# A change to a kernel

A Trainium2 kernel in raw Bass. Each change is traced through the code before it is run; then its result is given, and at the end why.

## The inputs

From the reference program:

~~~python
D_MODEL = 1024
BATCH = 1
SEQ = 128
DEPTH = 4
DEC_BATCH = 1
DEC_SEQ = 128
PAST_LEN = 128
GRID_W = 64
N_MIXERS = 3
N_DN = (DEPTH + 2) // 3
N_SC = (DEPTH + 1) // 3
N_NA = DEPTH // 3
N_DENSE = (DEPTH + 1) // 2
N_MOE = DEPTH // 2
DN_DK = 128
DN_DV = 128
DN_HEADS = D_MODEL // DN_DK
DN_CONV = 3
DN_CHUNK = 64
SC_CONV = 3
NA_HD = 64
NA_HEADS = D_MODEL // NA_HD
WIN_H = 8
WIN_W = 16
NA_QB = WIN_W
NA_KB = 2 * WIN_W
D_FF = 2816
N_EXPERTS = 8
TOP_K = 2
D_FF_EXPERT = 1408
EPS = 1e-6
NEG_INF = -1e30
kernel_name = "hybrid_diffusion_trunk_step"
~~~

The reference program's inputs, by name, type and shape:

~~~text
x_prompt: float32 [1, 128, 1024]
x_sample: float32 [1, 128, 1024]
state_dn: float32 [1, 2, 2, 8, 128, 128]
cache_na_k: float32 [1, 1, 16, 128, 64]
cache_na_v: float32 [1, 1, 16, 128, 64]
c: float32 [1, 1024]
c_ctx: float32 [1024]
ada_w: float32 [4, 1024, 6144]
ada_b: float32 [4, 6144]
norm_mix: float32 [4, 1024]
norm_ffn: float32 [4, 1024]
dn_w_in: float32 [2, 1024, 4096]
dn_w_ab: float32 [2, 1024, 32]
dn_conv: float32 [2, 3, 3072]
dn_a_log: float32 [2, 2, 8]
dn_dt_bias: float32 [2, 2, 8]
dn_norm: float32 [2, 128]
dn_w_out: float32 [2, 1024, 1024]
sc_w_in: float32 [1, 1024, 3072]
sc_conv: float32 [1, 3, 1024]
sc_w_out: float32 [1, 1024, 1024]
na_w_qkv: float32 [1, 1024, 3072]
na_q_norm: float32 [1, 64]
na_k_norm: float32 [1, 64]
na_rpb: float32 [1, 16, 15, 31]
na_w_out: float32 [1, 1024, 1024]
ff_w_gu: float32 [2, 1024, 5632]
ff_w_down: float32 [2, 2816, 1024]
moe_router: float32 [2, 1024, 8]
moe_w_gu: float32 [2, 8, 1024, 2816]
moe_w_down: float32 [2, 8, 1408, 1024]
~~~

## The kernel

This version passes the check below. Parts that the changes do not touch are left out, as marked.

~~~python
from contextlib import ExitStack
import numpy as np
import concourse.bass as bass
from concourse import mybir
ALU = mybir.AluOpType
ACT = mybir.ActivationFunctionType
AX = mybir.AxisListType
F32 = mybir.dt.float32
P = 128
DM = 1024
KC = DM // P
T = 128
# ... lines 13 to 22 left out
SLOTS = 11
# ... lines 24 to 26 left out
HB = 64
CAP, SMALL_CAP, BLK, GW, DW = 96, 64, 32, 384, 256
STEPS, QUARTER = 3, 256
# ... lines 30 to 37 left out
C_ID, C_ONE, C_TF, C_TB, C_BLK, C_NAM, C_IDC, C_LEV = 0, 128, 256, 384, 512, 640, 768, 832
# ... lines 39 to 87 left out
class Plan:
    def __init__(self):
        self.first, self.slot, self.before, self.arrived = [], [], [], []
        self.scratch, self.scratch_before, self.moe_slot, self.moe_before = {}, {}, {}, {}
        self.ada = {}
        holder, landed, ptr, held, k = [None] * SLOTS, [0] * SLOTS, 0, [], 0
# ... lines 94 to 133 left out
def trunk(nc, a, outs):
    y_p, y_s, new_dn, new_k, new_v = outs
    with ExitStack() as ctx:
# ... lines 137 to 155 left out
        ps = ctx.enter_context(nc.psum_tensor("ps", [P, 8, 512], F32))
        y_rows = nc.dram_tensor("y_rows", (RND * P, DM), F32, kind="Internal").ap()
        rpad = nc.dram_tensor("rpb_rows", (NH * 3, GRID_W * 127), F32, kind="Internal").ap()
        ident = cst[:, C_ID:C_ID + P]
# ... lines 160 to 192 left out
        xg = wk(2048, KC, P)
        ma_s, ma_T, mg_s = wk(3072, STEPS, GW), wk(4480, STEPS, GW), wk(5888, GW)
# ... lines 195 to 229 left out
        p_pro, p_ss, p_gu, p_ab, p_at = (sem("p_" + n) for n in ("pro", "ss", "gu", "ab", "at"))
# ... lines 231 to 235 left out
        d_chain, d_pro, d_x, d_h, d_prod, d_act, d_mix, d_conv, d_l2, d_vt, d_kt, d_ct = (
# ... lines 237 to 242 left out
        a_chain, a_pro, a_sq, a_rs, a_h, a_pj, a_sl, a_silu, a_l2sq, a_l2n, a_l2r, a_gate = (
# ... lines 244 to 248 left out
        moe = {n: sem(f"m_{n}") for n in
             ("p_gu", "p_tr", "p_dn", "p_ga", "p_ht", "p_rt", "p_yt", "p_gd", "p_td",
              "a_silu", "a_at", "a_y", "a_xg", "a_ht", "a_lg", "a_lo", "a_sd", "a_td",
              "d_act", "d_y", "d_g", "d_xg", "d_ht", "d_sel", "d_np", "d_lg", "d_idx", "d_yt", "d_ad", "y_out", "o_all", "o_but",
# ... lines 253 to 265 left out
        NA_ACC = 7
        NA_PANELS = [2, 2, 2, 2, 0, 3, 3, 2, 0, 0]
        NA_DONE, NA_TURN = (3, 7), (4, 8)
        assert sum(NA_PANELS) == NA_GATES
        SMALL = {0: 48, 1: 64, 3: 112}
        FFN0 = {0: 0, 2: 22}
        FB = [0, 1, 7]
        GU_FREE = {0: 1, 1: 2, 4: 3, 5: 4, 2: 5, 3: 6, 6: 5, 7: 6}
# ... lines 274 to 279 stand in the diff
        def nth(hd, k, per):
            return 2 * per * (hd // 2) + 2 * k + hd % 2 + 1
        def head(l, j, p):
            h = 2 * j + p
            return h, 2 * (j % 2) + p, H * DN_LAYERS.index(l) + h, (2, 6)[j % 2] + p, 4 + p
        def ps4(b):
            return ps[:, b, :].rearrange("p (c n) -> p c n", c=4)
        def sv(i, *dims):
# ... lines 288 to 307 left out
        def ROWS512(l, core=False):
# ... lines 309 to 323 left out
        def _(sp):
            sp.dma_start(cst[:, 0:C_TF], a["consts"][:, 0:C_TF]).then_inc(consts_in, 16)
            sp.dma_start(xtok[:, 0, :], a["x_prompt"][0]).then_inc(x_in, 16)
            sp.dma_start(xtok[:, 1, :], a["x_sample"][0]).then_inc(x_in, 16)
            done = [0]
# ... lines 329 to 332 left out
            def free(kind, m):
                if kind == "moe":
                    if m in GU_FREE:
                        sp.wait_ge(moe["p_gu"], done[0] * 6 + (GU_FREE[m] - 6))
                    else:
                        sp.wait_ge(moe["p_dn"], done[0] * 4 + (DN_FREE[m] - 4))
                elif kind == "unit":
                    sp.wait_ge(unit_done, m + 1)
                elif m == 1:
                    sp.wait_ge(a_mix, KC)
                    sp.wait_ge(kv_out, 32)
                else:
                    sp.wait_ge(d_mix, 4 if m == 0 else 12)
                    for out in state_out:
                        sp.wait_ge(out, 64 if m == 0 else 128)
# ... lines 348 to 352 left out
            def rows(i):
# ... lines 354 to 358 left out
            def ffn_unit(s, landed, gate, up, down):
                g = ring[:, s, 0:KC * P].rearrange("p (k n) -> p k n", k=KC)
                v = ring[:, s, KC * P:2 * KC * P].rearrange("p (k n) -> p k n", k=KC)
                sp.dma_start(g, gate).then_inc(landed, 16)
                sp.dma_start(v, up).then_inc(landed, 16)
                sp.dma_start(ring[:, s, 2 * KC * P:SLOT], down).then_inc(landed, 16)
            for l in range(DEPTH):
# ... lines 366 to 369 left out
                for name, i in sequence(l):
                    if (l, name, i) == (0, "in", 0):
                        sp.dma_start(cst[:, C_TF:NCONST], a["consts"][:, C_TF:NCONST]).then_inc(consts_in, 16)
                    if name == "ada":
                        rows(i)
# ... lines 375 to 387 left out
                def expert(e, j):
                    gu, dn = a["moe_w_gu"][l // 2], a["moe_w_down"][l // 2]
                    e, x = bass.ds(e, 1), PLAN.moe_slot[l][j]
                    def columns(c, width):
                        sp.dma_start(ring[:, x, 0:KC * width].rearrange("p (k n) -> p k n", k=KC),
                                     gu[e, :, c:c + width].rearrange("e (k p) n -> p (e k) n", p=P)).then_inc(moe_in[j], 16)
                    def down(c, n, at):
                        sp.dma_start(ring[:, x, at:at + n * DM].rearrange("p (c n) -> p c n", c=n),
                                     dn[e, c * P:(c + n) * P, :].rearrange("e (c p) n -> p (e c) n", p=P)) \
                            .then_inc(moe_in[j], 16)
                    if j in GATE:
                        columns(GW * GATE.index(j), GW)
                    elif j in UP:
                        columns(DFE + GW * UP.index(j), GW)
                    elif j in (GATE_D, UP_D):
                        columns((DFE if j == UP_D else 0) + 3 * GW, DW)
                        down(j - GATE_D, 1, KC * DW)
                    else:
                        down(3 * j - 22, 3, 0)
                if l % 2 == 0:
# ... lines 408 to 410 left out
                    with sp.Fori(1, DFF // DFE) as it:
                        for j in range(SLOTS):
                            sp.wait_ge(unit_done, it * SLOTS + (n0 + j - SLOTS + 1))
                            dense(it, j)
                else:
                    for j in range(SLOTS):
                        if PLAN.moe_before[l][j]:
                            free(*PLAN.moe_before[l][j])
                        expert(0, j)
                    sp.wait_ge(moe["d_np"], l // 2 + 1)
                    n_last = sp.value_load(rounds[0:1, 0:1], min_val=1, max_val=1 + EXTRA)
                    n_more = sp.snap(n_last + (NARROW - 1))
                    with sp.Fori(0, n_more) as r:
                        e = sp.value_load(order_e[0:1, bass.ds(r + 1, 1)], min_val=0, max_val=NE - 1)
# ... lines 425 to 432 stand in the diff
                    done[0] = sp.snap(done[0] + n_more + 1)
            sp.wait_ge(d_fin, 2)
            sp.dma_start(y_p[0], xtok[:, 0, :]).then_inc(y_out, 16)
            sp.wait_ge(d_fin, 4)
            sp.dma_start(y_s[0], xtok[:, 1, :]).then_inc(y_out, 16)
            sp.wait_ge(y_out, 32)
        @block.gpsimd
        def _(po):
            def rows(k, r0, src):
                po.dma_start(prow[r0:r0 + src.shape[0], k, 0:src.shape[1]], src).then_inc(par_in, 16)
            for l in range(DEPTH):
                rows(l, 0, a["ada_b"][l].rearrange("(n p) -> n p", p=P))
                rows(l, 48, a["norm_mix"][l].rearrange("(n p) -> n p", p=P))
                rows(l, 56, a["norm_ffn"][l].rearrange("(n p) -> n p", p=P))
            for l in DN_LAYERS:
                for j in range(3):
                    rows(4 + l, 24 * j, a["dn_conv"][l // 3, j].rearrange("(n p) -> n p", p=P))
                rows(4 + l, 72, a["dn_norm"][l // 3:l // 3 + 1])
            for j in range(3):
                rows(5, 8 * j, a["sc_conv"][0, j].rearrange("(n p) -> n p", p=P))
            for half in range(2):
                for r, nm in enumerate(("na_q_norm", "na_k_norm")):
# ... lines 455 to 474 left out
            done = [0]
            def experts(l):
                i, q0 = l // 2, done[0]
                po.wait_ge(moe["d_np"], i + 1)
                n_last = po.value_load(rounds[0:1, 0:1], min_val=1, max_val=1 + EXTRA)
                done[0] = po.snap(q0 + n_last + NARROW)
                def fetch(dst, x, landed):
                    for g in range(2):
                        po.indirect_dma_start(dst[:, g, :], None, y_rows,
                                              bass.IndirectOffsetOnAxis(ap=rows_at[:, g, x:x + 1], axis=0)) \
                            .then_inc(landed[g], 16)
                po.wait_ge(moe["y_out"], done[0] * 64)
# ... lines 487 to 491 left out
                po.wait_ge(moe["y_out"], done[0] * 64 + 64)
# ... lines 493 to 536 left out
        def _(pe):
            def mm(out, lhsT, rhs, start=True, stop=True, **kw):
                return pe.matmul(out, lhsT, rhs, start=start, stop=stop, **kw)
# ... lines 540 to 551 left out
            pe.transpose(ps[:, 1, 0:16], prow[0:16, 8, :], ident[0:16, 0:16]).then_inc(p_pro, 1)
# ... lines 553 to 605 left out
            def deltanet(l):
# ... lines 607 to 640 left out
                halves = {13: (1,), 14: (4,), 15: (7,)}
# ... lines 642 to 717 left out
                    def f(h, w, hd, X, Y):
                        pe.wait_ge(a_ut, nth(hd, lev - 1, LEV))
                        for c, r in blocks():
                            ins = mm(ps[r, X, HB * c:HB * c + HB], AT(l, w)[r, c, r], UT(l, w)[r, 0, c, :])
                        ins.then_inc(p_w, 1)
                    return f
                def s_ut(lev):
                    def f(h, w, hd, X, Y):
                        pe.wait_ge(d_m, nth(hd, lev - 1, LEV - 1))
                        last = lev == LEV - 1
                        if not last:
                            for c, r in blocks():
                                mm(utps(Y, 0, c, r), UT(l, w)[r, 1, c, :], MW(l, w)[r, c, :], False, False,
                                   skip_group_check=True)
                        for c, r in blocks():
                            ins = mm(utps(Y, 1, c, r), MW(l, w)[r, c, :], UT(l, w)[r, 1, c, :], False, last,
                                     skip_group_check=True)
                        ins.then_inc(p_ut, 1)
                    return f
                def s_y(h, w, hd, X, Y):
                    pe.wait_ge(a_ut, nth(hd, LEV - 1, LEV))
                    pe.wait_ge(d_r0, hd + 1)
                    for c, r in blocks():
                        v = vtok[:, h, 0, :] if c % 2 == 0 else R0(l, w)[:, c // 2, :]
                        ins = mm(ps[r, X, c * P:(c + 1) * P], UT(l, w)[r, 1, c, :], v[r, :], c == 0, False,
                                 skip_group_check=True)
                    ins.then_inc(p_y, 1)
                lo, hi = slice(0, HB), slice(HB, P)
# ... lines 746 to 758 left out
                def s_tz(h, w, hd, X, Y):
                    pe.wait_ge(a_z, hd + 1)
                    for c, src, dst in half:
                        ins = mm(ps[dst, X, c * P:(c + 1) * P], UT(l, w)[dst, 1, c, :], TT(l, w)[dst, c, :], False,
                                 True, skip_group_check=True)
# ... lines 764 to 832 left out
            def attention(l):
# ... lines 834 to 888 left out
                def values(j):
# ... lines 890 to 894 left out
                    for hh in range(2):
                        r, h = slice(64 * hh, 64 * hh + 64), 2 * j + hh
                        c = slice(h * HD, (h + 1) * HD)
# ... lines 898 to 901 left out
                for x in range(KC + 2):
# ... lines 903 to 906 left out
                    for _ in range(NA_PANELS[x]):
# ... lines 908 to 914 left out
            done = [0]
            def experts(l):
                s, i, q0 = 2 * l + 1, l // 2, done[0]
                mm(ps[:, 1, 0:P], ones, tri[0])
                pe.wait_ge(small_in, SMALL[l] + (16 if l == 3 else 0))
                for k in range(KC):
                    pe.wait_ge(d_h, 8 * s + k + 1)
                    pe.wait_ge(a_h, 8 * s + k + 1)
                    for g in range(2):
                        ins = mm(ps[:, 2, 8 * g:8 * g + 8], hT[:, k, g * P:(g + 1) * P], rout[:, k, :],
                                 k == 0 and g == 0, k == KC - 1, skip_group_check=True)
                ins.then_inc(moe["p_rt"], 1)
                for m in range(4):
                    for c in range(4):
                        g, k = m // 2, 4 * (m % 2) + c
                        ins = pe.transpose(ps[:, 4 + m, c * P:(c + 1) * P], hT[:, k, g * P:(g + 1) * P], ident)
# ... lines 931 to 933 left out
                mm(ps[:, 3, 0:16], tri[0], sv(SEL, 16), True, False, skip_group_check=True)
                mm(ps[:, 3, 8:16], ones, sel[:, 0, :], False, True, skip_group_check=True).then_inc(moe["p_rt"], 1)
# ... lines 936 to 943 left out
                    ins.then_inc(moe["p_ga"], 1)
                def weights(j, width):
                    return ring[:, PLAN.moe_slot[l][j], 0:KC * width].rearrange("p (k n) -> p k n", k=KC)
                def down_rows(c):
                    j, at = (GATE_D + c, KC * DW) if c < 2 else (8 + (c - 2) // 3, (c - 2) % 3 * DM)
                    return ring[:, PLAN.moe_slot[l][j], at:at + DM]
                def landed(q, j):
                    pe.wait_ge(moe_in[j], q * (32 if j in (GATE_D, UP_D) else 16)
# ... lines 952 to 966 stand in the diff
                        pe.wait_ge(moe["a_xg"], q + (i + 1))
                        pe.wait_ge(moe["d_xg"], q + (i + 1))
                    if s == 2:
                        pe.wait_ge(moe["d_act"], q * 3 + 1)
                    columns(q, s, GATE[s], GATE_D, PG[s])
                    columns(q, s, UP[s], UP_D, PU[s])
                def turn(q, s):
# ... lines 974 to 983 stand in the diff
                    if s == 0 and not first:
                        pe.wait_ge(moe["a_y"], q)
                        pe.wait_ge(moe["d_y"], q)
                    for j in {0: (8,), 1: (9,), 2: (10,), 3: ()}[s]:
                        landed(q, j)
# ... lines 989 to 1054 stand in the diff
                    for k in range(KC):
                        ins = mm(ps[:, bank, at:at + width], xg[:, k, :], w[:, k, :], k == 0, k == KC - 1)
                    return ins
                def gate_up_wide(q, s):
                    if s == 0:
                        pe.wait_ge(moe["a_xg"], q + (i + 1))
                        pe.wait_ge(moe["d_xg"], q + (i + 1))
                    if s == 2:
                        pe.wait_ge(moe["d_act"], q * 3 + 1)
                    whole(q, GATE[s], PG[s], 0, GW).then_inc(moe["p_gu"], 1)
                    whole(q, UP[s], PU[s], 0, GW).then_inc(moe["p_gu"], 1)
                def turn_wide(q, s):
                    pe.wait_ge(moe["d_act"], q * 3 + (s + 1))
                    if s > 0:
                        pe.wait_ge(moe["a_at"], q * 3 + s)
                    if s == 2:
                        pe.wait_ge(moe["a_td"], q - (7 * i + 6))
                    for c in range(3):
                        ins = pe.transpose(ps[:, 6, c * P:(c + 1) * P], ma_s[:, s, c * P:(c + 1) * P], ident)
                    ins.then_inc(moe["p_tr"], 1)
                def turn_last(q):
                    pe.wait_ge(moe["d_ad"], q - (7 * i + 6))
                    pe.wait_ge(moe["a_at"], q * 3 + 2)
                    for c in range(2):
                        ins = pe.transpose(ps[:, 6, c * P:(c + 1) * P], ma_sd[:, c * P:(c + 1) * P], ident)
                    ins.then_inc(moe["p_td"], 1)
                def down_wide(q, s):
                    if s < 3:
                        pe.wait_ge(moe["a_at"], q * 3 + (s + 1))
# ... lines 1084 to 1088 left out
                    for j in {0: (8,), 1: (9,), 2: (10,), 3: ()}[s]:
                        landed(q, j)
                    for c in range(3 * s, min(3 * s + 3, 11)):
                        w = down_rows(c)
                        lhsT = ma_T[:, s, P * (c % 3):P * (c % 3 + 1)] if s < 3 else ma_Td[:, P * (c - 9):P * (c - 8)]
                        for x in range(2):
                            ins = mm(ps[:, 4 + x, :], lhsT, w[:, 512 * x:512 * x + 512], c == 0, c == 10)
                    ins.then_inc(moe["p_dn"], 1)
                def wide(q):
# ... lines 1098 to 1101 left out
                    whole(q, GATE_D, 7, 0, DW)
                    whole(q, UP_D, 7, DW, DW).then_inc(moe["p_gd"], 1)
# ... lines 1104 to 1141 left out
                pe.wait_ge(moe["a_xg"], done[0] + (i + 1))
                pe.wait_ge(moe["d_xg"], done[0] + (i + 1))
# ... lines 1144 to 1150 left out
            def ffn(l):
                n0, c0 = PLAN.first[l]["ffn"], FFN0[l]
                revs = DFF // DFE
                def gate_up(it, j, first):
                    n = n0 + j
                    pe.wait_ge(slot_in[PLAN.slot[n]], it * 48 + PLAN.arrived[n])
                    if not first or j >= 3:
                        pe.wait_ge(d_act, it * SLOTS + (c0 + j - last_in(j) + 1))
# ... lines 1159 to 1166 left out
                    ins.then_inc(p_gu, 1)
                def down(it, j, start=False, stop=False):
                    pe.wait_ge(d_act, it * SLOTS + (c0 + j + 1))
# ... lines 1170 to 1208 left out
        def _(act):
# ... lines 1210 to 1214 left out
            def f(out, in_, fn, **kw):
                return act.activation(out, in_, fn, **kw)
# ... lines 1217 to 1219 left out
            f(csil[:].rearrange("p g k -> p (g k)"), sv(LG, 16), ACT.Silu).then_inc(a_pro, 1)
# ... lines 1221 to 1255 left out
            def deltanet(l):
# ... lines 1257 to 1260 left out
                for w in range(13):
                    if w < 12:
# ... lines 1263 to 1265 left out
                        f(CB(l, w % 2).rearrange("p c g n -> p (c g) n")[:, :, 1:129], ps4(w % 2),
                          ACT.Copy).then_inc(a_pj, 1)
# ... lines 1268 to 1289 left out
                def s_qe(h, w, hd, X, Y):
                    act.wait_ge(d_dec, hd + 1)
                    f(flat(TT(l, w)), flat(TT(l, w)), ACT.Exp).then_inc(a_dec, 1)
                    f(QE(l, w), ps4(X)[:, 1:4:2, :], ACT.Exp).then_inc(a_qe, 1)
                def s_ut(lev):
                    def g(h, w, hd, X, Y):
# ... lines 1296 to 1298 left out
                        f(UT(l, w).rearrange("p u c n -> p (u c n)")[:, first:last], ps[:, Y, first:last],
                          ACT.Copy).then_inc(a_ut, 1)
                    return g
                def s_y(h, w, hd, X, Y):
                    act.wait_ge(p_y, hd + 1)
                    f(flat(MM(l, w)), ps[:, X, :], ACT.Copy).then_inc(a_y, 1)
# ... lines 1305 to 1310 left out
                def s_o(h, w, hd, X, Y):
# ... lines 1312 to 1315 left out
                    f(flat(STG(l, h % 2)), ps[:, X, NT:2 * NT], ACT.Copy).then_inc(a_o, 1)
# ... lines 1317 to 1334 left out
            def shortconv(l):
                u = PLAN.first[l]["in"]
                for j in range(4):
                    if j >= 2:
                        act.wait_ge(d_mix, MIX0[l] + j - 1)
                    for part, t in ((0, sc_b), (1, sc_c)):
                        act.wait_ge(unit_done, u[3 * j + part] + 1)
                        f(t[:, j % 2].rearrange("p c n -> p (c n)"), ps[:, (3 * j + part) % 2, :],
                          ACT.Copy).then_inc(a_pj, 1)
            def attention(l):
                u = PLAN.first[l]["in"]
                dest = [pair(t, w) for t in (qT, kT, mixT) for w in range(4)]
                for w in range(12):
                    act.wait_ge(unit_done, u[w] + 1)
                    f(dest[w], ps[:, w % 2, :], ACT.Copy).then_inc(a_pj, 1)
                groups(l, [pair(qT, w) for w in range(4)] + [pair(kT, w) for w in range(4)], 0, 1.0 / HD,
                       lambda w: act.wait_ge(a_pj, PJ0[l] + 12) if w == 0 else None)
                def expo(j):
# ... lines 1353 to 1356 left out
                    for hh in range(2):
                        for m, (x, y) in enumerate(((0, 2 * P), (2 * P, 3 * P))):
# ... lines 1359 to 1362 left out
                def turned(j):
                    act.wait_ge(p_pt, j + 1)
                    f(PT(j % 2)[:, 0, :], ps[:, 4, 0:384], ACT.Copy).then_inc(a_pt, 1)
                def mixed(j):
                    act.wait_ge(p_av, j + 1)
                    f(mixT[:, j, :], ps[:, 6, 0:NT], ACT.Copy).then_inc(a_mix, 1)
# ... lines 1369 to 1375 left out
            done = [0]
            def experts(l):
                i, q0 = l // 2, done[0]
                act.wait_ge(moe["d_lg"], i + 1)
                f(sv(CMB, 16), sv(CMB, 16), ACT.Exp).then_inc(moe["a_lg"], 1)
                for m in range(0, 4, 2):
                    act.wait_ge(moe["p_ht"], 4 * i + m + 1)
                    f(h_tok[:, m // 2, 0:512], ps[:, 4 + m, :], ACT.Copy).then_inc(moe["a_ht"], 1)
                def tokens(q):
                    act.wait_ge(moe["p_ga"], q * 2 + (2 * i + 1))
                    f(xg[:, 0:4, :].rearrange("p k n -> p (k n)"), ps[:, 7, :], ACT.Copy).then_inc(moe["a_xg"], 1)
                def gated(q, s, first):
# ... lines 1388 to 1400 stand in the diff
                    f(y_w[:, 0:512], ps[:, 4, :], ACT.Copy).then_inc(moe["a_y"], 1)
                def store(q, r):
                    act.wait_ge(moe["a_y"], q + 1)
                    act.wait_ge(moe["d_y"], q + 1)
                    for x in range(4):
                        act.dma_start(y_rows[bass.ds(r * P, CAP), QUARTER * x:QUARTER * (x + 1)]
                                      .rearrange("(b t) n -> t b n", b=STEPS), y_e[BLK * x:BLK * (x + 1)]) \
                            .then_inc(moe["y_out"], 16)
                def output_small(q):
                    act.wait_ge(moe["p_dn"], q * 4 + 4)
                    act.wait_ge(moe["y_out"], q * 64 + 64)
                    f(y_m[0:64, :], ps[0:64, 4, :], ACT.Copy).then_inc(moe["a_y"], 1)
                def store_small(q, r):
                    act.wait_ge(moe["a_y"], q + 1)
                    act.wait_ge(moe["d_y"], q + 1)
                    for x in range(4):
# ... lines 1417 to 1439 stand in the diff
                        output_small(q - 1)
                    gated(q, 0, first)
                    if not first:
                        store_small(q - 1, r - 1)
                    gated(q, 1, first)
                    turned(q, 0, first)
                    gated(q, 2, first)
                    turned(q, 1, first)
                    tokens(q + 1)
                    turned(q, 2, first)
                def store_wide(q, r):
                    act.wait_ge(moe["a_y"], q + 1)
                    act.wait_ge(moe["d_y"], q + 1)
                    for x in range(4):
                        act.dma_start(y_rows[bass.ds(r * P + BLK * x, BLK), :], y_w[BLK * x:BLK * (x + 1), :]) \
                            .then_inc(moe["y_out"], 16)
                def gated_wide(q, s):
                    act.wait_ge(moe["p_gu"], q * 6 + (2 * s + 1))
                    if s == 2:
                        act.wait_ge(moe["d_ad"], q - (7 * i + 6))
                    else:
                        act.wait_ge(moe["d_act"], q * 3 + s)
                    f(mg_s, ps[:, PG[s], 0:GW], ACT.Silu).then_inc(moe["a_silu"], 1)
                def turned_wide(q, s):
                    act.wait_ge(moe["p_tr"], q * 3 + (s + 1))
                    act.wait_ge(moe["p_dn"], q * 4)
                    f(ma_T[:, s, :], ps[:, 6, 0:GW], ACT.Copy).then_inc(moe["a_at"], 1)
                def wide(r):
# ... lines 1468 to 1472 left out
                    act.wait_ge(moe["d_act"], q * 3 + 2)
                    f(mg_s[:, 0:DW], ps[:, 7, 0:DW], ACT.Silu).then_inc(moe["a_sd"], 1)
# ... lines 1475 to 1477 left out
                    act.wait_ge(moe["p_dn"], q * 4)
                    f(ma_Td, ps[:, 6, 0:DW], ACT.Copy).then_inc(moe["a_td"], 1)
# ... lines 1480 to 1495 left out
                done[0] = act.snap(q0 + n_last + NARROW)
                act.wait_ge(moe["d_idx"], i + 1)
                act.wait_ge(moe["lo_in"], 32 * (i + 1))
                for g in range(2):
                    ins = f(y_lo[:, g, :], y_lo[:, g, :], ACT.Copy, scale=w_hi_lo[:, g, 1:2])
                ins.then_inc(moe["a_lo"], 1)
            def ffn(l):
                c0 = FFN0[l]
                def unit(it, j, first):
                    act.wait_ge(p_gu, it * SLOTS + (c0 + j + 1))
                    if not first or j >= 3:
                        act.wait_ge(d_act, it * SLOTS + (c0 + j - last_in(j) + 1))
                    f(gate_s[:, j % 3, :], ps[:, FB[j % 3], 0:NT], ACT.Silu).then_inc(a_silu, 1)
# ... lines 1509 to 1519 left out
        def _(dve):
# ... lines 1521 to 1599 left out
            def deltanet(l):
# ... lines 1601 to 1714 left out
                    def f(h, w, hd, X, Y):
                        dve.wait_ge(p_w, nth(hd, lev - 1, LEV - 1))
                        tt(four(MW(l, w)), ps[:, X, 0:4 * HB].rearrange("p (d g n) -> p d g n", d=2, g=2), level(lev),
                           ALU.mult).then_inc(d_m, 1)
                    return f
                def s_v(h, w, hd, X, Y):
                    dve.wait_ge(p_tz, hd + 1)
                    tt(VS(l, h % 2), ps4(X)[:, 0:4:2, :], every(BKD, 2, h), ALU.mult)
                    tt(MM(l, w), ps4(X), every(BETA, 4, h), ALU.mult).then_inc(d_v, 1)
# ... lines 1724 to 1831 left out
            done = [0]
# ... lines 1833 to 1943 left out
            def experts(l):
                i, q0 = l // 2, done[0]
# ... lines 1946 to 1953 left out
                def tokens(q):
                    dve.wait_ge(moe["p_ga"], q * 2 + (2 * i + 2))
                    cp(xg[:, 4:8, :].rearrange("p k n -> p (k n)"), ps[:, 2, :]).then_inc(moe["d_xg"], 1)
                def output(q):
                    dve.wait_ge(moe["p_dn"], q * 4 + 4)
                    dve.wait_ge(moe["y_out"], q * 64 + 64)
                    cp(y_e[:, 2, :], ps[:, 5, 0:QUARTER]).then_inc(moe["d_y"], 1)
                def output_wide(q):
                    dve.wait_ge(moe["p_dn"], q * 4 + 4)
                    dve.wait_ge(moe["y_out"], q * 64 + 64)
                    cp(y_w[:, 512:1024], ps[:, 5, :]).then_inc(moe["d_y"], 1)
                def gated_wide(q, s):
                    dve.wait_ge(moe["a_silu"], q * 3 + (s + 1))
                    dve.wait_ge(moe["p_gu"], q * 6 + (2 * s + 2))
                    dve.wait_ge(moe["p_tr"], q * 3 + (s - 2))
                    tt(ma_s[:, s, :], mg_s, ps[:, PU[s], 0:GW], ALU.mult).then_inc(moe["d_act"], 1)
                def wide(r):
# ... lines 1971 to 1974 left out
                    tt(ma_sd, mg_s[:, 0:DW], ps[:, 7, DW:2 * DW], ALU.mult).then_inc(moe["d_ad"], 1)
                    chosen(q + 1, r + 1)
                    gated_wide(q, 2)
                    tokens(q + 1)
                    output_wide(q)
                def gated(q, s, first):
                    dve.wait_ge(moe["a_silu"], q * 3 + (s + 1))
# ... lines 1982 to 2006 stand in the diff
                    if not first:
                        output_small(q - 1)
                    gated(q, 0, first)
                    gated(q, 1, first)
                    chosen(q + 1, r + 1)
                    gated(q, 2, first)
                    tokens(q + 1)
                dve.wait_ge(moe["p_rt"], 3 * i + 3)
# ... lines 2015 to 2026 left out
                done[0] = dve.snap(q0 + n_last + NARROW)
# ... lines 2028 to 2032 left out
                for g in range(2):
                    t = slice(g * P, (g + 1) * P)
# ... lines 2035 to 2041 left out
            def ffn(l):
                c0, revs = FFN0[l], DFF // DFE
                def unit(it, j, first):
                    dve.wait_ge(a_silu, it * SLOTS + (c0 + j + 1))
                    if not first or j >= 3:
                        dve.wait_ge(unit_done, it * SLOTS + (PLAN.first[l]["ffn"] + j - last_in(j) + 1))
                    tt(act_s[:, j % 3, :], gate_s[:, j % 3, :], ps[:, FB[j % 3], NT:2 * NT], ALU.mult) \
                        .then_inc(d_act, 1)
# ... lines 2050 to 2088 left out
~~~

## The check

Each version is built for the chip and then run in the instruction-level simulator with its race detector on. The run must end, and the outputs must be finite and agree with the reference within bounds. A version can fail by a data race, a semaphore race, a deadlock, NaN or inf, wrong values, a read of memory that it has not written, or a refusal by the build. The simulator fills memory that was never written with NaN and refuses most reads of bytes that still belong to an earlier tile.

## Change 1, to the kernel above

~~~diff
--- before.py
+++ after.py
@@ -274,6 +274,9 @@
         DN_FREE = {8: 2, 9: 3, 10: 4}
         GATE, UP, GATE_D, UP_D = [0, 4, 6], [1, 5, 7], 2, 3
         PG, PU = [0, 2, 0], [1, 3, 1]
+        HW, SW = GW // 2, [GW // 2, GW // 2 + P, GW // 2]
+        D_PARTS = {1: [(0, 0, 0, 256), (1, 256, 0, 128)], 2: [(1, 0, 128, 128), (2, 128, 0, 256)]}
+        D_AT = {(9, 0): (1, 0), (10, 0): (1, 1), (9, 1): (1, 2), (10, 1): (2, 0), (9, 2): (2, 1), (10, 2): (2, 2)}
         ROWS = [64, 64, 64, 64, 73, 24, 2, 73]
         def last_in(j):
             return 3 if j >= 3 else {0: 2, 1: 2, 2: 5}[j]
@@ -425,8 +428,6 @@
                         for j in (0, 1, 4, 5, 2, 3, 6, 7, 8, 9, 10):
                             if j in GU_FREE:
                                 sp.wait_ge(moe["p_gu"], (done[0] + r) * 6 + GU_FREE[j])
-                                if j in (GATE_D, UP_D):
-                                    sp.wait_ge(moe["p_dn"], (done[0] + r) * 4 + 1)
                             else:
                                 sp.wait_ge(moe["p_dn"], (done[0] + r) * 4 + DN_FREE[j])
                             expert(e, j)
@@ -952,15 +953,16 @@
                                + (32 if j in (GATE_D, UP_D) else 16))
                 def columns(q, s, j, j_d, bank):
                     landed(q, j)
-                    if s == 0:
+                    if s == 1:
                         landed(q, j_d)
                     w, w_d = weights(j, GW), weights(j_d, DW)
                     for k in range(KC):
                         for b in range(STEPS):
-                            mm(ps[BLK * b:BLK * (b + 1), bank, 0:GW], xg[:, k, BLK * b:BLK * (b + 1)], w[:, k, :],
-                               k == 0, k == KC - 1)
-                        ins = mm(ps[CAP:P, bank, 0:DW], xg[:, k, BLK * s:BLK * (s + 1)], w_d[:, k, :],
-                                 k == 0, k == KC - 1)
+                            ins = mm(ps[BLK * b:BLK * (b + 1), bank, 0:GW], xg[:, k, BLK * b:BLK * (b + 1)], w[:, k, :],
+                                     k == 0, k == KC - 1)
+                        for n, (b, at, c, width) in enumerate(D_PARTS.get(s, ())):
+                            ins = mm(ps[CAP:P, bank, at:at + width], xg[:, k, BLK * b:BLK * (b + 1)],
+                                     w_d[:, k, c:c + width], k == 0 and n == 0, k == KC - 1, skip_group_check=True)
                     ins.then_inc(moe["p_gu"], 1)
                 def gate_up(q, s, first):
                     if s == 0:
@@ -974,10 +976,11 @@
                     pe.wait_ge(moe["d_act"], q * 3 + (s + 1))
                     if s > 0:
                         pe.wait_ge(moe["a_at"], q * 3 + s)
-                    for c in range(2):
-                        pe.transpose(ps[:, 6, c * P:(c + 1) * P], ma_s[:, s, c * P:(c + 1) * P], ident)
-                    pe.transpose(ps[:, 6, 2 * P:2 * P + CAP], ma_s[0:CAP, s, 2 * P:3 * P], ident[0:CAP, 0:CAP]) \
-                        .then_inc(moe["p_tr"], 1)
+                    rows = P if s else CAP
+                    for c in range(3):
+                        ins = pe.transpose(ps[:, 6, c * P:c * P + rows], ma_s[0:rows, s, c * P:(c + 1) * P],
+                                           ident[0:rows, 0:rows])
+                    ins.then_inc(moe["p_tr"], 1)
                 def down(q, s, first):
                     if s < 3:
                         pe.wait_ge(moe["a_at"], q * 3 + (s + 1))
@@ -989,66 +992,78 @@
                     for c in range(3 * s, min(3 * s + 3, 11)):
                         w = down_rows(c)
                         for b in range(STEPS):
-                            x = P * (c % 3) + BLK * b if s < 3 else P * (c - 9) + CAP
-                            lhsT = ma_T[:, s if s < 3 else b, x:x + BLK]
+                            of, at = (s, P * (c % 3) + BLK * b) if s < 3 else (D_AT[c, b][0], P * D_AT[c, b][1] + CAP)
+                            lhsT = ma_T[:, of, at:at + BLK]
                             for g in range(4):
                                 ins = mm(ps[BLK * g:BLK * (g + 1), 4 + b // 2, QUARTER * (b % 2):QUARTER * (b % 2 + 1)],
                                          lhsT, w[:, QUARTER * g:QUARTER * (g + 1)], c == 0 and b % 2 == 0, c == 10,
                                          skip_group_check=True)
                     ins.then_inc(moe["p_dn"], 1)
-                def columns_small(q, pieces, bank, done):
-                    for j, _ in pieces:
-                        landed(q, j)
+                def halves(q, j, width, bank, at):
+                    landed(q, j)
+                    w = weights(j, 2 * width)
                     for k in range(KC):
-                        for x, (j, width) in enumerate(pieces):
+                        for x in range(2):
                             for b in range(2):
                                 t = 2 * x + b
-                                ins = mm(ps[BLK * t:BLK * (t + 1), bank, 0:width], xg[:, k, BLK * b:BLK * (b + 1)],
-                                         weights(j, width)[:, k, :], k == 0, k == KC - 1)
-                    ins.then_inc(moe["p_gu"], done)
+                                ins = mm(ps[BLK * t:BLK * (t + 1), bank, at:at + width], xg[:, k, BLK * b:BLK * (b + 1)],
+                                         w[:, k, x * width:(x + 1) * width], k == 0 and at == 0, k == KC - 1,
+                                         skip_group_check=True)
+                    return ins
+                def gate_up_small(q, s):
+                    if s == 0:
+                        pe.wait_ge(moe["a_xg"], q + (i + 1))
+                        pe.wait_ge(moe["d_xg"], q + (i + 1))
+                    if s == 2:
+                        pe.wait_ge(moe["d_act"], q * 3 + 1)
+                    for j, j_d, bank in ((GATE[s], GATE_D, PG[s]), (UP[s], UP_D, PU[s])):
+                        ins = halves(q, j, HW, bank, 0)
+                        if s == 1:
+                            ins = halves(q, j_d, P, bank, HW)
+                        ins.then_inc(moe["p_gu"], 1)
                 def turn_small(q, s):
-                    pe.wait_ge(moe["d_act"], q * 3 + (1 + 2 * s))
+                    pe.wait_ge(moe["d_act"], q * 3 + (s + 1))
+                    if s > 0:
+                        pe.wait_ge(moe["a_at"], q * 3 + s)
+                    lo, hi = slice(0, 64), slice(64, P)
+                    pe.transpose(ps[:, 6, 0:P], ma_s[:, s, 0:P], ident)
+                    pe.transpose(ps[:, 6, P:P + 64], ma_s[hi, s, 64:HW], ident[hi, hi])
+                    pe.transpose(ps[lo, 6, 64:P], ma_s[lo, s, P:HW], ident[lo, lo])
+                    ins = mm(ps[hi, 6, 64:P], ma_s[hi, s, 0:64], ident[hi, hi])
                     if s == 1:
-                        pe.wait_ge(moe["a_at"], q * 3 + 1)
-                    for c in range(2 if s else 3):
-                        ins = pe.transpose(ps[:, 6, c * P:(c + 1) * P], ma_s[:, s, c * P:(c + 1) * P], ident)
-                    if s == 1:
-                        ins = pe.transpose(ps[:, 6, 2 * P:2 * P + 64], ma_s[0:64, s, 2 * P:3 * P], ident[0:64, 0:64])
-                    ins.then_inc(moe["p_tr"], 1 + s)
+                        ins = pe.transpose(ps[:, 6, HW:HW + P], ma_s[:, s, HW:HW + P], ident)
+                    ins.then_inc(moe["p_tr"], 1)
                 def down_small(q, s):
-                    pe.wait_ge(moe["a_at"], q * 3 + (1 + 2 * s))
+                    if s < 3:
+                        pe.wait_ge(moe["a_at"], q * 3 + (s + 1))
                     if s == 0:
                         pe.wait_ge(moe["a_y"], q)
                         pe.wait_ge(moe["d_y"], q)
-                        for j in (8, 9):
-                            landed(q, j)
-                    else:
-                        landed(q, 10)
-                    for c in (range(6, 11) if s else range(6)):
-                        w, n = down_rows(c), c - 6 * s
+                    for j in {0: (8,), 1: (9,), 2: (10,), 3: ()}[s]:
+                        landed(q, j)
+                    for c in range(3 * s, min(3 * s + 3, 11)):
+                        w = down_rows(c)
                         for b in range(2):
-                            at = P * (n % 3) + 64 * (n // 3) + BLK * b
+                            of, at = (s, 64 * (c % 3) + BLK * b) if s < 3 else (1, HW + 64 * (c - 9) + BLK * b)
                             for x in range(2):
                                 t = 2 * x + b
-                                ins = mm(ps[BLK * t:BLK * (t + 1), 4 + x, :], ma_T[:, s, at:at + BLK],
+                                ins = mm(ps[BLK * t:BLK * (t + 1), 4 + x, :], ma_T[:, of, at:at + BLK],
                                          w[:, 512 * x:512 * x + 512], c == 0, c == 10, skip_group_check=True)
-                        if c in (2, 4, 7, 10):
-                            ins.then_inc(moe["p_dn"], 1)
+                    ins.then_inc(moe["p_dn"], 1)
                 def small(q):
-                    pe.wait_ge(moe["a_xg"], q + (i + 1))
-                    pe.wait_ge(moe["d_xg"], q + (i + 1))
-                    columns_small(q, ((GATE[0], GW), (GATE[1], GW)), PG[0], 1)
-                    columns_small(q, ((UP[0], GW), (UP[1], GW)), PU[0], 3)
-                    columns_small(q, ((GATE[2], GW), (GATE_D, DW)), PG[1], 1)
-                    columns_small(q, ((UP[2], GW), (UP_D, DW)), PU[1], 1)
+                    gate_up_small(q, 0)
+                    gate_up_small(q, 1)
                     turn_small(q, 0)
                     down_small(q, 0)
-                    pe.wait_ge(moe["d_act"], q * 3 + 3)
+                    gate_up_small(q, 2)
+                    turn_small(q, 1)
+                    down_small(q, 1)
                     pe.wait_ge(moe["d_g"], q + (i + 2))
                     gather(0)
                     gather(1)
-                    turn_small(q, 1)
-                    down_small(q, 1)
+                    turn_small(q, 2)
+                    down_small(q, 2)
+                    down_small(q, 3)
                 def whole(q, j, bank, at, width):
                     landed(q, j)
                     w = weights(j, width)
@@ -1388,13 +1403,17 @@
                     act.wait_ge(moe["p_gu"], q * 6 + (2 * s + 1))
                     if not first or s > 0:
                         act.wait_ge(moe["d_act"], q * 3 + s)
-                    f(mg_s[0:CAP, DW:GW], ps[0:CAP, PG[s], DW:GW], ACT.Silu)
-                    f(mg_s[:, 0:DW], ps[:, PG[s], 0:DW], ACT.Silu).then_inc(moe["a_silu"], 1)
+                    rows = P if s else CAP
+                    f(mg_s[0:rows, :], ps[0:rows, PG[s], 0:GW], ACT.Silu).then_inc(moe["a_silu"], 1)
                 def turned(q, s, first):
                     act.wait_ge(moe["p_tr"], q * 3 + (s + 1))
                     if not first:
                         act.wait_ge(moe["p_dn"], q * 4)
-                    f(ma_T[:, s, 0:2 * P + CAP], ps[:, 6, 0:2 * P + CAP], ACT.Copy).then_inc(moe["a_at"], 1)
+                    if s == 0:
+                        f(ma_T[:, s, :].rearrange("p (c n) -> p c n", c=3)[:, :, 0:CAP], ps4(6)[:, 0:3, 0:CAP], ACT.Copy) \
+                            .then_inc(moe["a_at"], 1)
+                    else:
+                        f(ma_T[:, s, :], ps[:, 6, 0:GW], ACT.Copy).then_inc(moe["a_at"], 1)
                 def output(q):
                     act.wait_ge(moe["p_dn"], q * 4 + 4)
                     act.wait_ge(moe["y_out"], q * 64 + 64)
@@ -1417,23 +1436,25 @@
                         act.dma_start(y_rows[bass.ds(r * P, 64), QUARTER * x:QUARTER * (x + 1)],
                                       y_m[64 * (x // 2):64 * (x // 2) + 64, QUARTER * (x % 2):QUARTER * (x % 2 + 1)]) \
                             .then_inc(moe["y_out"], 16)
+                def gated_small(q, s):
+                    act.wait_ge(moe["p_gu"], q * 6 + (2 * s + 1))
+                    act.wait_ge(moe["d_act"], q * 3 + s)
+                    f(mg_s[:, 0:SW[s]], ps[:, PG[s], 0:SW[s]], ACT.Silu).then_inc(moe["a_silu"], 1)
+                def turned_small(q, s):
+                    act.wait_ge(moe["p_tr"], q * 3 + (s + 1))
+                    act.wait_ge(moe["p_dn"], q * 4)
+                    f(ma_T[:, s, 0:SW[s]], ps[:, 6, 0:SW[s]], ACT.Copy).then_inc(moe["a_at"], 1)
                 def small(r):
                     q = q0 + r
                     output(q - 1)
-                    act.wait_ge(moe["p_gu"], q * 6 + 1)
-                    act.wait_ge(moe["d_act"], q * 3)
-                    f(mg_s, ps[:, PG[0], 0:GW], ACT.Silu).then_inc(moe["a_silu"], 1)
+                    gated_small(q, 0)
                     store(q - 1, r - 1)
-                    act.wait_ge(moe["p_gu"], q * 6 + 5)
-                    act.wait_ge(moe["d_act"], q * 3 + 1)
-                    f(mg_s[0:64, DW:GW], ps[0:64, PG[1], DW:GW], ACT.Silu)
-                    f(mg_s[:, 0:DW], ps[:, PG[1], 0:DW], ACT.Silu).then_inc(moe["a_silu"], 2)
-                    act.wait_ge(moe["p_tr"], q * 3 + 1)
-                    act.wait_ge(moe["p_dn"], q * 4)
-                    f(ma_T[:, 0, :], ps[:, 6, 0:GW], ACT.Copy).then_inc(moe["a_at"], 1)
+                    gated_small(q, 1)
+                    turned_small(q, 0)
+                    gated_small(q, 2)
+                    turned_small(q, 1)
                     tokens(q + 1)
-                    act.wait_ge(moe["p_tr"], q * 3 + 3)
-                    f(ma_T[:, 1, 0:2 * P + 64], ps[:, 6, 0:2 * P + 64], ACT.Copy).then_inc(moe["a_at"], 2)
+                    turned_small(q, 2)
                 def body(r, first):
                     q = q0 + r
                     if not first:
@@ -1982,25 +2003,24 @@
                     dve.wait_ge(moe["p_gu"], q * 6 + (2 * s + 2))
                     if not first:
                         dve.wait_ge(moe["p_tr"], q * 3 + (s - 2))
-                    tt(ma_s[0:CAP, s, DW:GW], mg_s[0:CAP, DW:GW], ps[0:CAP, PU[s], DW:GW], ALU.mult)
-                    tt(ma_s[:, s, 0:DW], mg_s[:, 0:DW], ps[:, PU[s], 0:DW], ALU.mult).then_inc(moe["d_act"], 1)
+                    rows = P if s else CAP
+                    tt(ma_s[0:rows, s, :], mg_s[0:rows, :], ps[0:rows, PU[s], 0:GW], ALU.mult).then_inc(moe["d_act"], 1)
                 def output_small(q):
                     dve.wait_ge(moe["p_dn"], q * 4 + 4)
                     dve.wait_ge(moe["y_out"], q * 64 + 64)
                     cp(y_m[64:P, :], ps[64:P, 5, :]).then_inc(moe["d_y"], 1)
+                def gated_small(q, s):
+                    dve.wait_ge(moe["a_silu"], q * 3 + (s + 1))
+                    dve.wait_ge(moe["p_gu"], q * 6 + (2 * s + 2))
+                    dve.wait_ge(moe["p_tr"], q * 3 + (s - 2))
+                    tt(ma_s[:, s, 0:SW[s]], mg_s[:, 0:SW[s]], ps[:, PU[s], 0:SW[s]], ALU.mult).then_inc(moe["d_act"], 1)
                 def small(r):
                     q = q0 + r
                     output(q - 1)
-                    dve.wait_ge(moe["a_silu"], q * 3 + 1)
-                    dve.wait_ge(moe["p_gu"], q * 6 + 4)
-                    dve.wait_ge(moe["p_tr"], q * 3 - 2)
-                    tt(ma_s[:, 0, :], mg_s, ps[:, PU[0], 0:GW], ALU.mult).then_inc(moe["d_act"], 1)
-                    dve.wait_ge(moe["a_silu"], q * 3 + 3)
-                    dve.wait_ge(moe["p_gu"], q * 6 + 6)
-                    dve.wait_ge(moe["p_tr"], q * 3 - 1)
-                    tt(ma_s[0:64, 1, DW:GW], mg_s[0:64, DW:GW], ps[0:64, PU[1], DW:GW], ALU.mult)
-                    tt(ma_s[:, 1, 0:DW], mg_s[:, 0:DW], ps[:, PU[1], 0:DW], ALU.mult).then_inc(moe["d_act"], 2)
+                    gated_small(q, 0)
+                    gated_small(q, 1)
                     chosen(q + 1, r + 1)
+                    gated_small(q, 2)
                     tokens(q + 1)
                 def body(r, first):
                     q = q0 + r
~~~

### Trace

1. The diff, in order.
- Constants: HW=192, SW=[192,320,192], D_PARTS, D_AT.
- `sp` round loop: the `p_dn` wait for slots 2 and 3 goes.
- `columns`: the D columns move from all three steps to s=1 and s=2, in partitions 96:128 of banks 2, 3, 0, 1.
- `turn`: 96 rows at s=0, 128 after; bank 6.
- `down`: lhsT taken through D_AT.
- Small round on PE: `halves`, `gate_up_small`, `turn_small`, `down_small` now run in steps 0..2 (plus down 3), with unit increments of p_gu, p_tr, p_dn.
- ACT: `gated`, `turned`, `gated_small`, `turned_small`; `mg_s`, `ma_T`, a_silu, a_at.
- DVE: `gated`, `gated_small`; `ma_s`, d_act.

2. Coverage of the body's D columns. At s=1, `(0, 0, 0, 256), (1, 256, 0, 128)`: block 0 gets all 256 D columns at 0:256, and block 1 gets D columns 0:128 at 256:384. At s=2, block 1 gets D columns 128:256 at 0:128, and block 2 gets 0:256 at 128:384. Each (block, half) appears once, and 384 columns fill exactly GW.
D_AT against that: (9,0) step 1 group 0; (10,0) step 1 group 1; (9,1) step 1 group 2; (10,1) step 2 group 0; (9,2) and (10,2) step 2 groups 1 and 2. All six agree. `P * D_AT[c, b][1] + CAP` picks columns 96:128 of the group, which are the transposed rows 96:128.

3. Written bits in quadrant 3. Does the second part lose its sum, or add to an old one? At k=0, n=0 has start=True, which clears the 2 KiB bank in quadrant 3 and sets the bits of its own columns. n=1 has start=False on disjoint columns whose bits are clear, so it overwrites, and k=1..7 add. At s=2 the split is 0:128 then 128:384, likewise. Blocks 0..2 are in quadrants 0..2, each with its own start at k=0. This matches the Trainium skill's PSUM page: clearing is per bank and quadrant, and groups sharing one need disjoint columns.

4. Body, s=0. Nobody writes rows 96:128 of banks 0 and 1 there. `rows = P if s else CAP` limits ACT, DVE and the transpose to 96 rows, with `ident[0:rows, 0:rows]`. Each transpose gives [128, 96] at columns 0:96, 128:224, 256:352. ACT copies `ps4(6)[:, 0:3, 0:CAP]`, exactly those. `down` at s=0 reads offsets 128*(c%3)+32*b, up to 96 within a group. No unwritten byte is read. `down(q,3)` reads ma_T steps 1 and 2, awaited by down 1 and down 2. The next round's `turned` waits for `p_dn >= q * 4`, so they live long enough.

5. D weights. `landed(q, j_d)` moves to s=1. s=0 no longer reads them. s=2 follows s=1. `landed` needs 32 for slots 2 and 3, so the down rows stored there are covered too, provided down 0 comes after gate_up 1.

6. Removed `p_dn` wait. Slots 2 and 3 also hold down rows 0 and 1: `(GATE_D + c, KC * DW) if c < 2`, read in down 0. Can SP overwrite them while down 0 reads? GU_FREE gives 5 and 6, the increments of gate_up s=2. New small order: gate_up 0, gate_up 1, turn 0, down 0, gate_up 2. Matmuls complete in program order, as the TensorE page of the Trainium skill states, so p_gu = 6q+5 comes after down 0. The old small round did all its `columns_small` calls before any down, which explains the wait removed.
For body and wide the order of down 0 and gate_up 2 is in lines left out. Partial evidence: `free` admits slots 2 and 3 at the next layer on p_gu alone, and wide leaves four lines before its D columns, which fit gate_up 0, gate_up 1, turn 0, down 0. Nothing printed contradicts it.
The other slots: 8 (rows 2..4) is done after down 1, 9 (5..7) after down 2, 10 (8..10) after down 3. DN_FREE 2, 3, 4 agrees.

7. `halves`. weights(j, 384) is split at 192, weights(j_d, 256) at 128. t=2x+b puts each result in quadrant t. For at=0, start is True at k=0 in all four quadrants. For at=192, start is never True; columns 192:320 have clear bits since the preceding start in that bank, so k=0 overwrites. 320 columns fit a bank.

8. `turn_small` layout. Rows 0:64 hold features 0:192 of 64 tokens, rows 64:128 features 192:384.
- The first transpose puts features 0:128 in columns 0:64; columns 64:128 are temporary.
- The second takes hi 64:192, features 256:384, into columns 128:192.
- The third puts lo 128:192, features 128:192, in partitions 0:64 of columns 64:128.
- The last, `mm(ps[hi, 6, 64:P], ma_s[hi, s, 0:64], ident[hi, hi])`, puts features 192:256 in partitions 64:128.
Both overwrites start a new group, so nothing adds. `64 * (c % 3) + BLK * b` reads exactly this. At s=1 columns 192:256 hold chunk 9 and 256:320 chunk 10, matching `HW + 64 * (c - 9)`.
All operands pair equal partition ranges, starting at 0 or 64. Shapes are legal: K=64 or 128, M=64 or 128.

9. Can these four writes collide? Issue is in order and MATMULs complete in order, so the first transpose and its overwrites are ordered. However, transposes two and three use rows 64:128 and rows 0:64 and both write bank 6, quadrants 0 and 1. The PSUM page warns that different row tiles writing one bank and quadrant at once raise a collision on the chip. Nothing stands between them. This remains a real hardware doubt; whether the simulator models overlap of row tiles is not shown by the code. Three and four write different quadrants.

10. Small-round counts with q. Per round: p_gu 6, p_tr 3, p_dn 4, a_silu 3, a_at 3, d_act 3, the same totals as a body round, so later rounds' thresholds hold.
Trip: ACT silu 0 waits p_gu 6q+1 and d_act 3q; DVE waits a_silu 3q+1, p_gu 6q+2, p_tr 3q-2. PE turn 0 waits d_act 3q+1. ACT turned 0 waits p_tr 3q+1. PE down 0 waits a_at 3q+1 and a_y, d_y q, which the output calls made first. gate_up 2 follows; ACT gated 2 needs p_gu 6q+5 and d_act 3q+2; DVE p_tr 3q. PE turn 1 waits d_act 3q+2, a_at 3q+1. gather needs d_g from `chosen`, which DVE runs after gated 1 and before gated 2. turn 2 needs d_act 3q+3 and a_at 3q+2. No cycle among the printed lines.

11. Reuse of banks and buffers. gate_up 2 rewrites banks 0 and 1 after d_act 3q+1, which follows both ACT and DVE reads. gather writes banks 2 and 7 after turn 1 waited d_act 3q+2, the last read of bank 2. xg is overwritten by `tokens` only after p_ga, issued behind gate_up 2. `mg_s` is guarded by d_act 3q+s, `ma_s[s]` by p_tr 3q+s-2, `ma_T` by p_dn 4q. Bank 6 at turn 1 and turn 2 is guarded by a_at; at turn 0 by the previous down 2's wait.

12. Unwritten data in small rounds: SW limits silu, product and copy to 192 or 320 columns, all four quadrants written. `ma_T[:, 2]` and `ma_s[:, 2]` exist, with STEPS=3. The aliases of y_m are left out; body rounds already use all three steps while y_m is being stored.

13. Weighing. Layouts, written bits and counts close. The riskiest access is SP's refill of slots 2 and 3, closed for the small round by `down_small(q, 0)` standing before `gate_up_small(q, 2)`, and only inferred for the other kinds. The second doubt is the row-tile pair in bank 6. Either would surface as B. The forecast is a pass.

Verdict before the run: it passes the check (chance of passing: 77 in 100).

### Result

The version failed with a data race.

~~~text
PsumBankConflict: PSUM bank conflict (core 0): PE WRITE(ps) and the earlier PE WRITE(ps) both use PSUM bank 6, partitions 0-31, and nothing orders them: the earlier instruction is PE instruction #3473 and engine PE is only synchronized with PE instructions through #3343. PSUM collision: two Tensor Engine matmuls from different row tiles (stationary operands at SBUF partitions 64 and 0, tiling mode 64x128) write the same PSUM bank quadrant (partitions 0-127 and 0-63) without ordering. The PE array runs different row tiles of one tiling mode concurrently; on trn2 this is NRT error 1004 (PSUM_COLLISION) at 4 or more fp32 columns per matmul and silently wrong sums at 1-2 columns.
Prior Instruction I-5176 :  PE Matmult out=[dt.float32@ps_set+3200:[[4096, 128], [1, 64]]] in=[dt.float32@cst_set+123840:[[1934, 64], [1, 64]], dt.float32@work_set+658496:[[10240, 64], [1, 128]]] start_tensor_calc=True stop_tensor_calc=True is_transpose=True tile_size=(64, 128) tile_position=(64, 0) 
Current Instruction I-5177 :  PE Matmult out=[dt.float32@ps_set+3136:[[4096, 64], [1, 64]]] in=[dt.float32@cst_set:[[1934, 64], [1, 64]], dt.float32@work_set+3200:[[10240, 64], [1, 64]]] start_tensor_calc=True stop_tensor_calc=True is_transpose=True tile_size=(64, 64) tile_position=(0, 0) 
~~~

## Trying a fix

Step 9 names this fault: I-5176 is the transpose of `ma_s[hi, s, 64:HW]`, rows 64, and I-5177 that of `ma_s[lo, s, P:HW]`, rows 0, both in bank 6, partitions 0-31. The repair must give all four writes one row tile.

~~~diff
--- before.py
+++ after.py
@@ -1028,7 +1028,7 @@
                     lo, hi = slice(0, 64), slice(64, P)
                     pe.transpose(ps[:, 6, 0:P], ma_s[:, s, 0:P], ident)
-                    pe.transpose(ps[:, 6, P:P + 64], ma_s[hi, s, 64:HW], ident[hi, hi])
-                    pe.transpose(ps[lo, 6, 64:P], ma_s[lo, s, P:HW], ident[lo, lo])
-                    ins = mm(ps[hi, 6, 64:P], ma_s[hi, s, 0:64], ident[hi, hi])
+                    mm(ps[:, 6, P:P + 64], ma_s[:, s, 64:HW], ident[:, hi])
+                    mm(ps[lo, 6, 64:P], ma_s[:, s, P:HW], ident[:, lo])
+                    ins = mm(ps[hi, 6, 64:P], ma_s[:, s, 0:64], ident[:, hi])
                     if s == 1:
                         ins = pe.transpose(ps[:, 6, HW:HW + P], ma_s[:, s, HW:HW + P], ident)
~~~

Every write of `turn_small` now contracts over all 128 partitions, so no two row tiles remain. The column slices of `ident` are zero in the unwanted half and select the same 64 tokens as before; that half of `ma_s` is written in each slice read. The layout in bank 6 and the `p_tr` counts stay. Risks are the plain matmuls in place of two transposes, and a hidden race in the refill of slots 2 and 3, whose wide order is left out. Chance of passing: 80 in 100.

The patched version passed the check.

The patched version passed, so the race is gone and no second fault showed; it was not run on a chip. The patch cures the fault and gives up the half-height row tiles of `turn_small`. "The repair must give all four writes one row tile" is too strong: only transposes two and three met in a bank and quadrant from different row tiles of one tiling mode, and different banks for the two row tiles, or a semaphore wait between them, would also do.

## Why change 1 failed

The deciding rule stands in the message and on the PSUM page of the Trainium skill: different row tiles of one tiling mode run concurrently and must not write one bank and quadrant unordered, even in disjoint columns. Before the change, the small round used full-height transposes and one from `ma_s[0:64, s, 2 * P:3 * P]`, and no row tile started at 64. A chip would be harmed: at 64 fp32 columns per matmul, the rule gives error 1004. The failing version was not run on one.

The trace in hindsight. Step 9 reached the very pair and wrote "Nothing stands between them". It then set the pair aside with "whether the simulator models overlap of row tiles is not shown by the code". Step 13 demoted a hazard whose rule had been quoted to a "doubt" and forecast a pass.

What was assumed is that a measured chip rule might go unchecked, although the check runs with a race detector on and lists a data race among its failures. Two writes with no wait between them were enough to decide: `ident[hi, hi]` into `ps[:, 6, P:P + 64]`, then `ident[lo, lo]` into `ps[lo, 6, 64:P]`, which share bank 6 in quadrants 0 and 1. In-order completion, used in steps 6 and 9, does not cover different row tiles of one tiling mode sharing a bank and quadrant.

The other suspicion of step 13, the refill of slots 2 and 3, is no fault on this evidence: the patched version restores no `p_dn` wait and passes in the simulator.

To carry over. When a change splits transposes or matmuls between different row tiles, such as stationary rows 0:64 and 64:128, list the bank and quadrants each one writes. Two different row tiles of one tiling mode meeting in one bank and quadrant with nothing to order them is a failure, even on disjoint columns and in program order on one engine.
